# A change to a kernel

A Trainium2 kernel in raw Bass. Each change is traced through the code before it is run; then its result is given, and at the end why.

## The inputs

From the reference program:

~~~python
D_MODEL = 1024
BATCH = 1
SEQ = 256
DEPTH = 2
CHUNK = 64
HEAD_DIM = 64
ATTN_WIDTH = D_MODEL // 2
RWKV_WIDTH = D_MODEL - ATTN_WIDTH
N_Q_HEADS = ATTN_WIDTH // HEAD_DIM
N_KV_HEADS = 2
GQA_GROUP = N_Q_HEADS // N_KV_HEADS
KV_WIDTH = N_KV_HEADS * HEAD_DIM
WINDOW = 128
WINDOW_CHUNKS = WINDOW // CHUNK
N_RWKV_HEADS = RWKV_WIDTH // HEAD_DIM
DECAY_LORA = max(32, int(round(1.8 * D_MODEL ** 0.5 / 32)) * 32)
AAA_LORA = max(32, int(round(1.8 * D_MODEL ** 0.5 / 32)) * 32)
GATE_LORA = max(32, int(round(0.6 * D_MODEL ** 0.8 / 32)) * 32)
RWKV_LNX_EPS = 64e-5
PEER_HEADS = 8
PEER_TOPK = 16
N_SUBKEYS = 128
N_EXPERTS = N_SUBKEYS * N_SUBKEYS
PEER_HALF = 128
PEER_TOKEN_BLOCK = 128
PLE_DIM = 256
NORM_EPS = 1e-6
NEG_INF = -1e30
OFF_Q = 0
OFF_K = OFF_Q + ATTN_WIDTH
OFF_V = OFF_K + KV_WIDTH
OFF_RWKV = OFF_V + KV_WIDTH
RWKV_IN = 3 * RWKV_WIDTH + DECAY_LORA + AAA_LORA + GATE_LORA
IN_WIDTH = OFF_RWKV + RWKV_IN
kernel_name = "hybrid_swa_rwkv7_peer_block"
~~~

The reference program's inputs, by name, type and shape:

~~~text
x: float32 [1, 256, 1024]
p: float32 [2, 1, 256, 256]
norm_mix: float32 [2, 1024]
w_in: float32 [2, 1024, 2592]
b_in: float32 [2, 2592]
attn_sinks: float32 [2, 8]
attn_out_norm: float32 [2, 512]
rwkv_mu: float32 [2, 1824]
rwkv_w0: float32 [2, 512]
rwkv_w_up: float32 [2, 64, 512]
rwkv_a0: float32 [2, 512]
rwkv_a_up: float32 [2, 64, 512]
rwkv_g_up: float32 [2, 160, 512]
rwkv_k_k: float32 [2, 512]
rwkv_k_a: float32 [2, 512]
rwkv_r_k: float32 [2, 8, 64]
rwkv_lnx_w: float32 [2, 512]
rwkv_lnx_b: float32 [2, 512]
w_out: float32 [2, 1024, 1024]
norm_ffn: float32 [2, 1024]
peer_wq: float32 [2, 1024, 2048]
peer_keys: float32 [2, 2, 128, 128]
peer_u: float32 [2, 16384, 1024]
peer_v: float32 [2, 16384, 1024]
norm_ple: float32 [2, 1024]
ple_proj: float32 [2, 256, 1024]
ple_gate: float32 [2, 1024, 1024]
norm_final: float32 [1024]
~~~

## The kernel

This version passes the check below. Parts that the changes do not touch are left out, as marked.

~~~python
from contextlib import ExitStack
import numpy as np
import concourse.bass as bass
from concourse import mybir
F32 = mybir.dt.float32
F32R = mybir.dt.float32r
F16 = mybir.dt.float16
U32 = mybir.dt.uint32
ALU = mybir.AluOpType
ACT = mybir.ActivationFunctionType
AX = mybir.AxisListType
P = 128
DEPTH, SEQ, D = 2, 256, 1024
TB = SEQ // P
KT = D // P
CHUNK, HD, NH, NKV = 64, 64, 8, 2
NCHUNK = SEQ // CHUNK
EPS, LNX_EPS = 1e-6, 64e-5
EXP_MINUS_HALF = float(np.exp(-0.5))
SLOPES = [float(2.0 ** (-8.0 * (h + 1) / NH)) for h in range(NH)]
RW_TILES, IN_TILES = 15, 21
QKV_TILES, T_K, T_V = 6, 4, 5
T_LORA, T_GATE = 12, 13
PH, TOPK, NSUB = 8, 16, 128
HC = 2 * PH
SLOTS = PH * TOPK
STARTS, WIDTHS = (0, 48, 80), (48, 32, 48)
NQ, WIDEST = len(WIDTHS), max(WIDTHS)
HELD = WIDTHS[0] + WIDTHS[1]
JOINT = NSUB - HELD
GROUP = 8
NGROUPS = SEQ // GROUP
REP = 8
GATE_UP = 2.0 ** 15
A_EXP, A_TOP, A_LOOP = 32, 44, 48
RING, SLABW = 4, 2048
S_IN, S_LORA, S_OUT, S_WQ, S_PEER, S_PLE, S_LAST, S_ALL = 0, 11, 12, 16, 24, 152, 156, 160
S_UV, S_VV = S_PEER + HELD // 2, S_PEER + HELD // 2 + JOINT
DEEP = 4
N_PRE, N_ALL = 45, 311
WQ_DVE = 4
N_EARLY = N_PRE - (HC - WQ_DVE)
POOL_WQ = HC - WQ_DVE
POOL_U = A_LOOP
POOL_ALL = POOL_WQ + POOL_U
DVE_U, DVE_V, DVE_ALL = HELD - POOL_U, 2 * NSUB - HELD, N_ALL - POOL_ALL
C_UV, C_VV = HELD, HELD + 2 * JOINT
C_GMIX, C_GFFN, C_GPLE, C_BIN, C_MU = 0, 8, 16, 24, 45
C_W0, C_A0, C_KK, C_KA, C_RK, C_LNW, C_LNB, C_AN, C_SINK, C_KEYS = 60, 64, 68, 72, 76, 80, 84, 88, 92, 100
NVEC = C_KEYS + 2 * NSUB
K_ID, K_ONES, K_PMASK, K_LMASK, K_EYE, K_RESET, K_DIST0, K_DIST1, K_IOTA, K_IOTA16 = 0, 128, 256, 384, 768, 832, 1088, 1216, 1472, 1600
NCONST = 1616
LEVELS = 6
PT_BANKS, AOT_BANKS = (3, 0, 1, 2, 3, 0), (2, 3)
def fills(layer, n):
    per_layer = S_ALL // RING - (1 if n % RING else 0)
    return layer * per_layer + n // RING + 1
def place_of(s):
    return s % HELD
def half(c):
    return slice(64 * c, 64 * c + 64)
def side(h, c):
    return (c + h) % 2
def skewed(h):
    return h // 2 if h % 2 == 0 else (h // 2 + 2) % 4
TOK_BANKS = (0, 4, 6)
PROD_BANKS = (0, 1, 2, 3, 4, 5, 6, 7)
SCAN_ORDER = (0, 1, 2, 3, 5, 4, 7, 6)
B_SA, B_Y, B_RHS, B_ST = 0, 2, 4, 6
def two_groups(g):
    order = []
    for i in range(4):
        order += [(4 * g + i, 0), (4 * g + 4 + i, 1)]
    for i in range(4):
        order += [(4 * g + i, 1), (4 * g + 4 + i, 0)]
    return order
class Tile:
    def __init__(self, layer, slab, half, count, low, by_pool):
        self.layer, self.slab, self.half, self.count, self.low, self.by_pool = layer, slab, half, count, low, by_pool
def projection_tile(layer, stage, k):
    slab, first = {"in": (S_IN, 0), "out": (S_OUT, IN_TILES), "wq": (S_WQ, IN_TILES + KT), "ple": (S_PLE, N_PRE)}[stage]
    peer = stage == "ple"
    by_pool = stage == "wq" and k >= WQ_DVE
    low = layer * POOL_ALL + k - WQ_DVE if by_pool else layer * DVE_ALL + first + k + (DVE_U + DVE_V - POOL_WQ) * peer
    return Tile(layer, slab + k // 2, k % 2, layer * N_ALL + first + k + 2 * NSUB * peer, low, by_pool)
def hybrid_encoder(nc, x, w_slabs, peer_slabs, vecs, consts, p_t, g_final, out):
    with ExitStack() as ctx:
        def sem(name):
            return ctx.enter_context(nc.semaphore(name))
        first = (nc.sbuf_base + 31) // 32 * 8
        def place(name, at, shape, dt=F32):
            return nc.alloc_sbuf_tensor_at(name, [P] + shape, dt, offset=4 * (first + at))
        xres = place("xres", 0, [TB, D])
        hTh = place("hTh", 2048, [KT, SEQ], F32R)
        hTl = place("hTl", 4096, [KT, SEQ], F32R)
        ring = place("ring", 6144, [RING, SLABW])
        cst = place("cst", 14336, [NCONST])
        gate_sum = place("gate_sum", 16016, [WIDTHS[1], GROUP])
        vec = place("vec", 16400, [DEPTH, NVEC])
        pTh = place("pTh", 17120, [DEPTH, 2, SEQ], F32R)
        pTl = place("pTl", 18144, [DEPTH, 2, SEQ], F32R)
        stat = place("stat", 19168, [256])
        M = 19424
        high = place("high", M, [DEEP, D], F32R)
        low = place("low", M + DEEP * D, [DEEP, D], F32R)
        R = M + 8192
        zeros = place("zeros", R + 25088, [P])
        iota_half = place("iota_half", R + 25216, [NSUB], F16)
        praw = place("praw", R + 24064, [DEPTH, 2, SEQ])
        xn = place("xn", R, [TB, D])
        gfin = place("gfin", R + 6144, [D])
# ... lines 112 to 126 left out
        PX = (place("PX0", M + 4096, [TB * NH, CHUNK]), place("PX1", M + 7168, [TB * NH, CHUNK]))
        X = place("X", R + 9216, [TB * NH, CHUNK])
        XS = place("XS", R + 10240, [TB * NH, CHUNK])
        XT = place("XT", R + 21504, [TB * NH, CHUNK])
# ... lines 131 to 150 left out
        ST = place("ST", R + 20480, [2, 4, HD])
# ... lines 152 to 155 left out
        GA = place("GA", R, [HELD, SEQ])
        WH = place("WH", R + 20480, [2, SEQ], F32R)
        WL = place("WL", R + 20992, [2, SEQ], F32R)
# ... lines 159 to 179 left out
        PS = ctx.enter_context(nc.psum_tensor("PS", [P, 8, 512], F32))
# ... lines 181 to 197 left out
        filled = [sem(f"filled{i}") for i in range(RING)]
        part_hi, low_dve, low_pool, part_used = (sem(n) for n in ("part_hi", "low_dve", "low_pool", "part_used"))
        zeros_made = sem("zeros_made")
        sumsq, rms, xn_ready, xT_ps, hT_hi, hT_lo = (sem(n) for n in ("sumsq", "rms", "xn_ready", "xT_ps", "hT_hi", "hT_lo"))
        x_ready, out_ps, gate_ps = (sem(n) for n in ("x_ready", "out_ps", "gate_ps"))
        bq_ready, in_evac, r_mixed, r_scaled, mixed = (sem(n) for n in ("bq_ready", "in_evac", "r_mixed", "r_scaled", "mixed"))
        vtA_ps, vtA_ready, sc_ps, lg_made, nm_ready, p_ready = (sem(n) for n in ("vtA_ps", "vtA_ready", "sc_ps", "lg_made", "nm_ready", "p_ready"))
        pT_ps, pT_ready, pv_ps, ao_ready, ao_ssq, ao_ms, ao_rms, ao_normed, aoT_ps, yTa_hi, yTa_ready = (
            sem(n) for n in ("pT_ps", "pT_ready", "pv_ps", "ao_ready", "ao_ssq", "ao_ms", "ao_rms", "ao_normed", "aoT_ps", "yTa_hi", "yTa_ready"))
        lora_in, lora_ps, gates_ready, g_ready = (sem(n) for n in ("lora_in", "lora_ps", "gates_ready", "g_ready"))
        kk_ready = sem("kk_ready")
        sqk_ready, kss_ps, kss_max, knorm, rn_ps, csum_ready, decay_ready = (
            sem(n) for n in ("sqk_ready", "kss_ps", "kss_max", "knorm", "rn_ps", "csum_ready", "decay_ready"))
        rk_ready, bonus_ps, bonus_ready, bkt_ready, tok_ps, tok_ready = (
            sem(n) for n in ("rk_ready", "bonus_ps", "bonus_ready", "bkt_ready", "tok_ps", "tok_ready"))
        prod_ps, prod_ready, prod_raw, kprod_ready, m_ps, xm_ready, px_ready, xpt_ps, x_ps, x_made, xs_ps, xs_made = (
            sem(n) for n in ("prod_ps", "prod_ready", "prod_raw", "kprod_ready", "m_ps", "xm_ready", "px_ready", "xpt_ps", "x_ps", "x_made", "xs_ps", "xs_made"))
        rhs_ps, rhs_ready, sa_ps, sa_ready, y_ps, y_ready, st_ps, st_ready, wend_ready = (
            sem(n) for n in ("rhs_ps", "rhs_ready", "sa_ps", "sa_ready", "y_ps", "y_ready", "st_ps", "st_ready", "wend_ready"))
        yc_ready, ysq_ready, yv_ready, ystd, yn_ready, yT_ps, yg_ready, yTr_hi, yTr_ready = (
            sem(n) for n in ("yc_ready", "ysq_ready", "yv_ready", "ystd", "yn_ready", "yT_ps", "yg_ready", "yTr_hi", "yTr_ready"))
        q_ready, psc_ps, psc_ready = (sem(n) for n in ("q_ready", "psc_ps", "psc_ready"))
        bd_ready, bexp_ready, slot_ready, slot_ps, slot_T = (sem(n) for n in ("bd_ready", "bexp_ready", "slot_ready", "slot_ps", "slot_T"))
        parts_made, repeated = sem("parts_made"), sem("repeated")
        is_i2_made, hots_made, spread_ps, gates_summed, gated = (sem(n) for n in ("is_i2_made", "hots_made", "spread_ps", "gates_summed", "gated"))
        ga_ready, w_hi, w_lo, peer_ps = (sem(n) for n in ("ga_ready", "w_hi", "w_lo", "peer_ps"))
        sgm_ready, ple_sum = (sem(n) for n in ("sgm_ready", "ple_sum"))
        out_ready, out_done = sem("out_ready"), sem("out_done")
        dve_step, act_step, pool_step = sem("dve_step"), sem("act_step"), sem("pool_step")
        block = ctx.enter_context(nc.Block())
        def raw(slab, part):
            return ring[:, slab % RING, part * D:(part + 1) * D]
        c0 = [N_ALL * L + N_PRE for L in range(DEPTH)]
# ... lines 231 to 234 left out
        def _(sp):
# ... lines 236 to 238 left out
            def load(layer, n, src):
                sp.dma_start(ring[:, n % RING, :], src).then_inc(filled[n % RING], 16)
            def wait_free(L, n):
# ... lines 242 to 246 left out
                elif before < S_LORA:
                    sp.wait_ge(low_dve, projection_tile(Lb, "in", min(2 * before + 1, IN_TILES - 1)).low + 1)
                elif before < S_WQ:
                    sp.wait_ge(low_dve, projection_tile(Lb, "out", 2 * (before - S_OUT) + 1).low + 1)
                elif before < S_PEER:
                    tile = projection_tile(Lb, "wq", 2 * (before - S_WQ) + 1)
                    sp.wait_ge(low_pool if tile.by_pool else low_dve, tile.low + 1)
                elif before >= S_PLE:
                    sp.wait_ge(low_dve, projection_tile(Lb, "ple", 2 * (before - S_PLE) + 1).low + 1)
                else:
                    sp.wait_ge(low_dve, v0[L] + DVE_V - 2 * (S_PLE - 1 - before))
            for L in range(DEPTH):
# ... lines 259 to 279 left out
                with sp.Fori(0, (S_PLE - S_VV) // RING - 1) as i:
                    for j in range(RING):
                        sp.wait_ge(low_dve, v0[L] + 2 * JOINT + 2 * (RING * i + j) + 2)
                        load(L, j, peer_slabs[L, RING * i + (j + S_VV - S_PEER + RING)])
                for n in range(S_PLE, S_LAST + 1):
# ... lines 285 to 298 left out
            def link(ins):
                steps[0] += 1
                ins.then_inc(pool_step, 1)
                pool.wait_ge(pool_step, steps[0])
            def norm(r):
                for tb in range(TB):
                    pool.wait_ge(sumsq, TB * r + tb + 1)
                    link(pool.tensor_scalar(rstd[:, tb:tb + 1], ssq[:, tb:tb + 1], EPS, None, ALU.add))
                    pool.tensor_tensor(rstd[:, tb:tb + 1], rstd[:, tb:tb + 1], minus_half, ALU.pow).then_inc(rms, 1)
# ... lines 308 to 326 left out
                def split_tile(half, place, count, j):
                    pool.wait_ge(part_hi, count + 1)
                    b = (c0[L] + j) % DEEP
                    pool.tensor_tensor(low[:, b], ring[:, place, half * D:(half + 1) * D], high[:, b].bitcast(F32), ALU.subtract).then_inc(low_pool, 1)
# ... lines 331 to 336 left out
        def _(act):
            steps = [0]
            def link(ins):
                steps[0] += 1
                ins.then_inc(act_step, 1)
                act.wait_ge(act_step, steps[0])
            def split(tile):
                if tile.count >= DEEP:
                    act.wait_ge(part_used, tile.count - DEEP + 1)
                act.wait_ge(filled[tile.slab % RING], 16 * fills(tile.layer, tile.slab))
                act.copy(high[:, tile.count % DEEP], raw(tile.slab, tile.half)).then_inc(part_hi, 1)
# ... lines 348 to 361 left out
            for L in range(DEPTH):
                V = vec[:, L]
                def early():
                    if L:
                        for k in range(1, 3):
                            split(projection_tile(L, "in", k))
                    else:
                        split(projection_tile(L, "in", 0))
                        act.wait_ge(in_v, 16)
# ... lines 371 to 376 left out
                def exps(tb):
                    act.wait_ge(nm_ready, TB * L + tb + 1)
                    lg = lg1 if tb else lg0
                    for h in range(NH):
                        c = tb * NH + h
                        act.activation(lg[:, h], lg[:, h], ACT.Exp, bias=anm[:, c:c + 1], accum_out=arow[:, c:c + 1])
                    act.activation(asink[:, tb * NH:(tb + 1) * NH], asink[:, tb * NH:(tb + 1) * NH], ACT.Exp).then_inc(p_ready, 1)
                def evacuate_pT(n):
                    act.wait_ge(pT_ps, 6 * L + n + 1)
                    src = PS[:, PT_BANKS[n]]
                    if n < 2:
                        act.copy(PT0[:, 4 * n:4 * n + 4], src.rearrange("p (a b) -> p a b", a=4)).then_inc(pT_ready, 1)
                    else:
                        act.copy(PT1[:, 2 * (n - 2):2 * (n - 1)], src.rearrange("p (a c b) -> p a c b", a=2, c=2)).then_inc(pT_ready, 1)
# ... lines 391 to 449 left out
                def token_order(n):
                    act.wait_ge(tok_ps, 2 * (3 * L + n + 1))
                    act.copy((vtok, btok, ktok)[n][:], PS[:, TOK_BANKS[n]:TOK_BANKS[n] + 2]).then_inc(tok_ready, 1)
# ... lines 453 to 463 left out
                def second_copies(n0):
                    act.wait_ge(xs_ps, n0 + 2)
                    act.copy(pair(XS, 0), PS[:, 4:6, 0:4 * CHUNK]).then_inc(xs_made, 2)
                for lv in range(LEVELS - 1):
                    n0 = 4 * ((LEVELS - 1) * L + lv)
                    for g in (0, 2):
                        act.wait_ge(x_ps, n0 + g + 2)
                        act.copy(pair(X, g), PS[:, g:g + 2, 0:4 * CHUNK]).then_inc(x_made, 2)
                        if g == 0:
                            second_copies(n0)
# ... lines 474 to 477 left out
                def square(c):
                    act.wait_ge(yc_ready, NCHUNK * L + c + 1)
                    act.activation(quarter(ysq, c), quarter(yc, c), ACT.Square, scale=HD ** -0.5).then_inc(ysq_ready, 1)
                def root(c):
                    act.wait_ge(yv_ready, NCHUNK * L + c + 1)
                    act.activation(gvar[:, 4 * c:4 * c + 4], gvar[:, 4 * c:4 * c + 4], ACT.Sqrt).then_inc(ystd, 1)
# ... lines 484 to 495 left out
                for n in range(2):
                    split(projection_tile(L, "out", 4 + n))
                    act.wait_ge(yg_ready, 2 * L + n + 1)
                    act.copy(hTh[:, 4 + 2 * n:6 + 2 * n], ytmp[:, 2 * n:2 * n + 2]).then_inc(yTr_hi, 1)
                for k in range(6, KT):
                    split(projection_tile(L, "out", k))
                for k in range(2):
                    split(projection_tile(L, "wq", k))
                def rest():
                    for k in range(2, 4):
                        split(projection_tile(L, "wq", k))
                norm(3 * L + 1, V[:, C_GFFN:C_GFFN + KT], rest)
                act.activation(stat[:, 152:153], minus_half, ACT.Gelu)
                def split_tile(count, j, place, half, fill):
                    act.wait_ge(part_used, c0[L] + count - DEEP + 1)
                    act.wait_ge(filled[place], fill)
                    act.copy(high[:, (c0[L] + j) % DEEP], ring[:, place, half * D:(half + 1) * D]).then_inc(part_hi, 1)
                def split_u(i, j):
                    split_tile(8 * i + j, j, j // 2 % RING, j % 2, 16 * fills(L, S_PEER + j // 2) + 16 * i)
                def scores_out(m):
                    act.wait_ge(psc_ps, HC * L + m + 1)
                    act.copy(sc[:, :, m], PS[:, m % 4, 0:SEQ].rearrange("p (a b) -> p a b", a=TB)).then_inc(psc_ready, 1)
                for m in range(HC):
                    tile = projection_tile(L, "wq", m)
                    act.wait_ge(part_used, tile.count + 1)
                    act.copy(qT[:, m], PS[:, 4 + m % 4, 0:SEQ]).then_inc(q_ready, 1)
                    if m + 4 < HC:
# ... lines 523 to 527 left out
                scores_out(HC - 1)
                def gelu(place, j):
                    act.activation(GA[:, bass.ds(place, 1)], PS[:, 6 + j % 2:7 + j % 2, 0:SEQ], ACT.Gelu).then_inc(ga_ready, 1)
                def split_uv(i, j, v):
                    split_tile(2 * RING * i + (C_UV + 2 * j + v), 2 * j + v, j % RING, v, 16 * fills(L, S_UV + j) + 16 * i)
                def split_vv(i, j):
                    split_tile(8 * i + (C_VV + j), j, j // 2 % RING, j % 2, 16 * fills(L, S_VV + j // 2) + 16 * i)
                def split_w(s, place, j, v_before):
                    act.wait_ge(part_used, c0[L] + 1 + v_before)
                    act.copy(WH[:, j % 2:j % 2 + 1], GA[:, bass.ds(place, 1)]).then_inc(w_hi, 1)
                g0 = NGROUPS * NQ * L
                def repeat(g, group, b):
                    if L or not isinstance(g, int) or g > 1:
                        act.wait_ge(hots_made, g0 - 1 + g)
                    tokens = bass.ds(GROUP * group, GROUP)
                    act.copy(repeats[:, b], decoded[:, :, tokens].unsqueeze(3).broadcast_to([P, 4, GROUP, REP])).then_inc(repeated, 1)
# ... lines 544 to 555 left out
                        act.wait_ge(bd_ready, TB * (L + 1))
                        act.activation(slot[:, 2], slot[:, 2], ACT.Exp).then_inc(bexp_ready, 1)
                    if e == A_TOP:
                        act.wait_ge(parts_made, L + 1)
                        repeat(0, 0, 0)
                        repeat(1, 1, 1)
                for e in range(A_LOOP, HELD):
                    if e < HELD - 4:
                        split_u((e + DEEP) // 8, (e + DEEP) % 8)
                    else:
                        split_uv(0, (e - HELD + 4) // 2, (e - HELD + 4) % 2)
                    gelu(e, e)
                    repeat(e - A_LOOP + 2, (e - A_LOOP + 2) % NGROUPS, e % 2)
                act.wait_ge(gated, NGROUPS * (NQ * L + 1))
                split_w(0, 0, 0, 0)
                def step(i, j, s, spreading=True):
                    act.wait_ge(w_lo, NSUB * L + 1 + s)
                    split_uv(i, j + 2, 0)
                    gelu(s, j)
                    split_w(s + 1, s + 1, j + 1, C_UV + 2 * s - 1)
                    split_uv(i, j + 2, 1)
                    if spreading:
                        repeat(s + (NGROUPS + 2), (s + 2) % NGROUPS if isinstance(s, int) else s + 2, j % 2)
                with act.Fori(0, NGROUPS // RING - 1) as i:
                    for j in range(RING):
                        step(i, j, RING * i + j)
                for s in range(NGROUPS - RING, JOINT - 2):
                    step(s // RING, s % RING, s, s < NGROUPS)
                for s in range(JOINT - 2, JOINT):
                    act.wait_ge(w_lo, NSUB * L + 1 + s)
                    act.wait_ge(part_used, c0[L] + C_UV + 2 * s + 1)
                    gelu(s, s)
                    if s + 1 == STARTS[1]:
                        act.wait_ge(gated, NGROUPS * (NQ * L + 2))
                    split_w(s + 1, s + 1, s + 1, C_UV + 2 * s - 1)
                    for n in ((0,), (1, 2))[s - JOINT + 2]:
                        split_vv(0, n)
                def late(n, i, j, place, more=True, again=False):
                    split_w(n, place, j + 1, C_VV - 1 + n)
                    if more:
                        split_vv(i, j + 3)
                    if again:
                        repeat(n + (2 * NGROUPS + 2), n + 2, j % 2)
                with act.Fori(0, NGROUPS // 8 - 1) as i:
                    for j in range(8):
                        late(8 * i + j, i, j, 8 * i + (j + JOINT + 1), again=True)
                for n in range(NGROUPS - 8, NGROUPS):
# ... lines 603 to 613 left out
                for k in range(KT):
                    act.wait_ge(xT_ps, 4 * (3 * L + 2) + k // 2 + 1)
                    act.activation(hTh[:, k], PS[:, k // 2, (k % 2) * SEQ:(k % 2 + 1) * SEQ], ACT.Identity, scale=V[:, C_GPLE + k:C_GPLE + k + 1]).then_inc(hT_hi, 1)
                norm(3 * L + 2, None)
                for k in range(5, 10):
                    split(projection_tile(L, "ple", k))
                act.activation(ahead, minus_half, ACT.Sigmoid)
                for n in range(4):
# ... lines 622 to 625 left out
                    else:
                        act.wait_ge(part_used, projection_tile(L, "ple", KT + 1).count + 1)
                    act.wait_ge(rms, TB * (3 * L + 2) + n // 2 + 1)
                    act.activation(sgm[:, n // 2, (n % 2) * 512:(n % 2 + 1) * 512], PS[:, n], ACT.Sigmoid, scale=rstd[:, n // 2:n // 2 + 1]).then_inc(sgm_ready, 1)
            norm(3 * DEPTH, None)
        @block.vector
        def _(dve):
            steps = [0]
            def link(ins):
                steps[0] += 1
                ins.then_inc(dve_step, 1)
                dve.wait_ge(dve_step, steps[0])
            def split(tile):
                dve.wait_ge(part_hi, tile.count + 1)
                b = tile.count % DEEP
                dve.tensor_tensor(low[:, b], raw(tile.slab, tile.half), high[:, b].bitcast(F32), ALU.subtract).then_inc(low_dve, 1)
            def norm(r, gain, meanwhile=None):
                for tb in range(TB):
                    dve.wait_ge(rms, TB * r + tb + 1)
                    dve.tensor_scalar(xn[:, tb], xres[:, tb], rstd[:, tb:tb + 1], None, ALU.mult).then_inc(xn_ready, 1)
                if meanwhile:
                    meanwhile()
                transposed_lows(r, gain)
            def transposed_lows(r, gain):
                for k in range(KT):
                    dve.wait_ge(hT_hi, KT * r + k // 2 * 2 + 2)
                    dve.scalar_tensor_tensor(hTl[:, k], PS[:, k // 2, (k % 2) * SEQ:(k % 2 + 1) * SEQ], gain[:, k:k + 1],
                                             hTh[:, k].bitcast(F32), ALU.mult, ALU.subtract).then_inc(hT_lo, 1)
            def bc(col, n):
                return col.unsqueeze(2).broadcast_to([P, col.shape[1], n])
            for L in range(DEPTH):
                V = vec[:, L]
                def early():
                    if L:
                        split(projection_tile(L, "in", 1))
                    else:
                        split(projection_tile(L, "in", 0))
                        dve.wait_ge(in_v, 16)
# ... lines 664 to 676 left out
                def logits(tb, h0, h1, banks):
                    nk = P * (tb + 1)
                    dist = cst[:, K_DIST1:K_DIST1 + nk] if tb else cst[:, K_DIST0:K_DIST0 + nk]
                    for h in range(h0, h1):
                        at, per = (h - h0) * nk, 512 // nk
                        src = PS[:, banks[(h - h0) // per], at % 512:at % 512 + nk]
                        ins = dve.scalar_tensor_tensor((lg1 if tb else lg0)[:, h], dist, -SLOPES[h], src, ALU.mult, ALU.add)
                    ins.then_inc(lg_made, 1)
                def maxima(tb):
                    c = slice(tb * NH, (tb + 1) * NH)
                    link(dve.tensor_reduce(amax[:, c], (lg1 if tb else lg0)[:], AX.X, ALU.max))
                    link(dve.tensor_tensor(amax[:, c], amax[:, c], sinks, ALU.max))
                    dve.tensor_scalar(anm[:, c], amax[:, c], -1.0, None, ALU.mult)
                    dve.tensor_tensor(asink[:, c], sinks, amax[:, c], ALU.subtract).then_inc(nm_ready, 1)
# ... lines 691 to 774 left out
                def product(n):
                    dve.wait_ge(prod_ps, 8 * L + n + 1)
                    s, q = 8 * (n // 2 % 2) + n % 2, n // 4
                    dve.tensor_tensor(prods[:, s:s + 7:2, 2 * q:2 * q + 2].rearrange("p s j b -> p s (j b)"),
                                      PS[:, PROD_BANKS[n]].rearrange("p (s b) -> p s b", s=4), pm, ALU.mult).then_inc(prod_ready, 1)
# ... lines 780 to 794 left out
                def second_copies(lv):
                    dve.wait_ge(xs_ps, 4 * ((LEVELS - 1) * L + lv) + 4)
                    dve.tensor_copy(pair(XS, 2), PS[:, 6:8, 0:4 * CHUNK]).then_inc(xs_made, 2)
# ... lines 798 to 891 left out
                def split_tile(count, j, place, half):
                    dve.wait_ge(part_hi, c0[L] + 1 + count)
                    b = (c0[L] + j) % DEEP
                    dve.tensor_tensor(low[:, b], ring[:, place, half * D:(half + 1) * D], high[:, b].bitcast(F32), ALU.subtract).then_inc(low_dve, 1)
                def top16(rows, values, vals, idx):
                    first, second = slice(0, 8), slice(8, 16)
# ... lines 898 to 942 left out
                def one_hots(g, b, chunk):
                    if L or not isinstance(g, int) or g > 1:
                        dve.wait_ge(spread_ps, g0 - 1 + g)
                    dve.wait_ge(repeated, g0 + 1 + g)
                    start, width = STARTS[chunk], WIDTHS[chunk]
                    iotas = iota_half[:].rearrange("p (a c) -> p a c", c=REP)
                    dve.tensor_tensor(is_i2[:, b, :, 0:width].rearrange("p t (a c) -> p t a c", c=REP),
                                      iotas[:, start // REP:(start + width) // REP].unsqueeze(1).broadcast_to([P, GROUP, width // REP, REP]),
                                      repeats[:, b, 1].unsqueeze(2).broadcast_to([P, GROUP, width // REP, REP]), ALU.is_equal).then_inc(is_i2_made, 1)
                    dve.tensor_tensor(hot1[:, b].rearrange("p t (a c) -> p t a c", c=REP),
                                      iotas.unsqueeze(1).broadcast_to([P, GROUP, NSUB // REP, REP]),
                                      repeats[:, b, 0].unsqueeze(2).broadcast_to([P, GROUP, NSUB // REP, REP]), ALU.is_equal)
                    dve.wait_ge(is_i2_made, g0 + 1 + g)
                    dve.tensor_tensor(hot2[:, b, :, :, 0:width].rearrange("p q t (a c) -> p q t a c", c=REP),
                                      is_i2[:, b, :, 0:width].rearrange("p t (a c) -> p t a c", c=REP).unsqueeze(1).broadcast_to([P, 2, GROUP, width // REP, REP]),
                                      repeats[:, b, 2:4].unsqueeze(3).broadcast_to([P, 2, GROUP, width // REP, REP]), ALU.mult).then_inc(hots_made, 1)
                def apply_gates(g, group, b, chunk):
                    start, width = place_of(STARTS[chunk]), WIDTHS[chunk]
                    acts = GA[:, start:start + width, bass.ds(GROUP * group, GROUP)]
                    if chunk == 1:
                        dve.wait_ge(gates_summed, NGROUPS * (L - 1) + 1 + g)
                        dve.scalar_tensor_tensor(acts, acts, 1 / GATE_UP, gate_sum[:], ALU.mult, ALU.mult).then_inc(gated, 1)
                    else:
                        dve.wait_ge(spread_ps, g0 + 1 + g)
                        dve.scalar_tensor_tensor(acts, acts, 1 / GATE_UP, PS[:, 4 + b, 0:GROUP * width].rearrange("p (t i) -> p i t", t=GROUP), ALU.mult, ALU.mult).then_inc(gated, 1)
                def sum_gates(g, b):
                    dve.wait_ge(spread_ps, g0 + 1 + g)
                    dve.tensor_reduce(gate_sum[:], PS[:, 4 + b].rearrange("p (t q i) -> p i t q", t=GROUP, q=2), AX.X, ALU.add).then_inc(gates_summed, 1)
                def split_w(s, place, j):
                    dve.wait_ge(w_hi, NSUB * L + 1 + s)
                    dve.tensor_tensor(WL[:, j % 2:j % 2 + 1], GA[:, bass.ds(place, 1)], WH[:, j % 2:j % 2 + 1].bitcast(F32), ALU.subtract).then_inc(w_lo, 1)
                def split_uv(s, j, v):
                    split_tile(2 * s + (C_UV + v), 2 * j + v, j % RING, v)
                def split_vv(n, j):
                    split_tile(n + C_VV, j, j // 2 % RING, j % 2)
                def split_u(e):
                    split_tile(e, e, e // 2 % RING, e % 2)
                one_hots(0, 0, 0)
                for e in range(POOL_U, POOL_U + 2):
                    split_u(e)
                dve.wait_ge(ga_ready, NSUB * L + STARTS[1])
                def first_chunk(g, b, last=False):
                    one_hots(g + 1, (b + 1) % 2, int(last))
                    apply_gates(g, g, b, 0)
                for e in range(A_LOOP, HELD):
                    if e < HELD - 2:
                        split_u(e + 2)
                    first_chunk(e - A_LOOP, e % 2, e == HELD - 1)
                split_uv(0, 0, 0)
                split_uv(0, 0, 1)
                split_w(0, 0, 0)
                def step(s, j, group, chunk, last=False):
                    one_hots(s + (NGROUPS + 1), (j + 1) % 2, chunk + last)
                    split_uv(s + 1, j + 1, 0)
                    sum_gates(s + NGROUPS, j % 2)
                    split_uv(s + 1, j + 1, 1)
                    apply_gates(s + NGROUPS, group, j % 2, chunk)
                    split_w(s + 1, s + 1, j + 1)
                dve.wait_ge(ga_ready, NSUB * L + STARTS[2])
                with dve.Fori(0, NGROUPS // RING - 1) as i:
                    for j in range(RING):
                        step(RING * i + j, j, RING * i + j, 1)
                for s in range(NGROUPS - RING, NGROUPS):
                    step(s, s % RING, s, 1, s == NGROUPS - 1)
                for s in range(NGROUPS, JOINT - 1):
                    split_uv(s + 1, s % RING + 1, 0)
                    split_uv(s + 1, s % RING + 1, 1)
                    split_w(s + 1, s + 1, s + 1)
                split_vv(0, 0)
                split_w(JOINT, JOINT, JOINT)
                dve.wait_ge(ga_ready, NSUB * (L + 1))
                def last_chunk(n, j, place, last=False):
                    split_vv(n + 1, j + 1)
                    if not last:
                        one_hots(n + (2 * NGROUPS + 1), (j + 1) % 2, 2)
                    apply_gates(n + 2 * NGROUPS, n, j % 2, 2)
                    split_w(n + (JOINT + 1), place, j + 1)
                with dve.Fori(0, NGROUPS // 8 - 1) as i:
                    for j in range(8):
                        last_chunk(8 * i + j, j, 8 * i + (j + JOINT + 1))
                for j in range(8):
                    n = NGROUPS - 8 + j
                    last_chunk(n, j, place_of(n + JOINT + 1), j == 7)
                with dve.Fori(NGROUPS // 8, HELD // 8 - 1) as i:
                    for j in range(8):
# ... lines 1028 to 1060 left out
        def _(pe):
# ... lines 1062 to 1075 left out
            def keep_warm(bank, n):
                for _ in range(n):
                    mm(PS[:, bank].rearrange("p (a b) -> p a b", a=4), nil, nil512, start=True, stop=True)
            def channel_rows(tile, dst, norm=None):
                pe.wait_ge(low_pool if tile.by_pool else low_dve, tile.low + 1)
                b, n = tile.count % DEEP, 0
                for k in range(KT):
                    if norm is not None:
                        pe.wait_ge(hT_lo, KT * norm + k + 1)
                    ks = slice(k * P, (k + 1) * P)
                    for w, h in ((high, hTh), (high, hTl), (low, hTh)):
                        ins = mm(dst, w[:, b, ks], h[:, k], start=n == 0, stop=n == 3 * KT - 1)
                        n += 1
                ins.then_inc(part_used, 1)
            def token_rows(L, stage, k0, hi, lo, ktiles, bank0, norm=None, first=True, last=True):
                for k in range(ktiles):
                    tile = projection_tile(L, stage, k0 + k)
                    pe.wait_ge(low_dve, tile.low + 1)
                    if norm is not None:
                        pe.wait_ge(hT_lo, KT * (norm + 1))
                    b = tile.count % DEEP
                    for tb in range(TB):
                        for c, (h, w) in enumerate(((hi, high), (hi, low), (lo, high))):
                            for s in range(2):
                                ins = mm(PS[:, bank0 + 2 * tb + s], h[:, k, tb * P:(tb + 1) * P], w[:, b, s * 512:(s + 1) * 512],
                                         start=first and k == 0 and c == 0, stop=last and k == ktiles - 1 and c == 2)
                    ins.then_inc(part_used, 1)
            def block_after_block(L, stage, k0, hi, lo, done):
                tiles = [projection_tile(L, stage, k0 + k) for k in range(2)]
                pe.wait_ge(low_dve, tiles[1].low + 1)
                for n in range(4):
                    rows, cols = slice(n // 2 * P, (n // 2 + 1) * P), slice(n % 2 * 512, (n % 2 + 1) * 512)
# ... lines 1108 to 1119 left out
            for L in range(DEPTH):
                V = vec[:, L]
                norm(3 * L)
                def scores(tb, h0, h1, banks):
                    nk = P * (tb + 1)
                    for h in range(h0, h1):
                        r = slice(64 * (h // 4), 64 * (h // 4) + 64)
                        at, per = (h - h0) * nk, 512 // nk
                        ins = mm(PS[:, banks[(h - h0) // per], at % 512:at % 512 + nk], aT[r, h % 4, tb * P:(tb + 1) * P], aT[r, T_K, 0:nk],
                                 start=True, stop=True)
                    ins.then_inc(sc_ps, 1)
# ... lines 1131 to 1204 left out
                def gate_products(t):
                    for n in range(2):
                        at = 512 * (n + 1) + t * P
                        ins = mm(PS[:, 2 + t // 2, (t % 2) * SEQ:(t % 2 + 1) * SEQ], w[:, at:at + P], xg_s[:, n], start=n == 0, stop=n == 1)
                    if t == 3:
                        ins.then_inc(lora_ps, 1)
# ... lines 1211 to 1221 left out
                def token_order(n, src):
                    for c in range(NCHUNK):
                        for h in range(NH):
                            o, r = c // 2 * 256 + h // 2 * HD, half(h % 2)
                            ins = mm(PS[half(side(h, c)), TOK_BANKS[n] + h % 2, o:o + HD], src[r, h // 2, 64 * c:64 * c + 64], ident[r, r], start=True, stop=True)
                            if c == NCHUNK - 1 and h >= NH - 2:
                                ins.then_inc(tok_ps, 1)
# ... lines 1229 to 1238 left out
                def chunk_products(q, u):
                    for i in range(4):
                        for odd, c in ((0, 0), (1, 0), (0, 1), (1, 1)):
                            h, r = 2 * i + odd, half(odd)
                            ins = mm(PS[half(side(h, c)), PROD_BANKS[4 * q + 2 * u + odd], i * P:(i + 1) * P],
                                     (bt, kt)[q][r, i, u * P + 64 * c:u * P + 64 * c + 64], ar[r, i, u, :, half(c)], start=True, stop=True)
                            if i == 3 and c == 1:
                                ins.then_inc(prod_ps, 1)
# ... lines 1247 to 1257 left out
                def columns(s):
                    return slice(CHUNK * (s % 4), CHUNK * (s % 4 + 1))
                def scan(bank, c, left, right, start, stop, done=None):
                    for n, h in enumerate(SCAN_ORDER):
                        o = (skewed(h) % 2) * HD
                        out = half(h % 2) if bank == B_ST else half(side(h, c))
                        ins = mm(PS[out, bank + skewed(h) // 2, o:o + HD], left(h), right(h), start=start and h // 2 % 2 == 0, stop=stop,
                                 skip_group_check=True)
                        if done is not None and n >= 6:
                            ins.then_inc(done, 1)
# ... lines 1268 to 1273 left out
                def values(c):
                    scan(B_RHS, c, product(2, c), token(vtok, c), True, c == 0, None if c else rhs_ps)
                def new_state(c):
                    scan(B_ST, c, token(ktok, c), token(vtok, c), True, False)
                ends_group = lambda g, s, c: (s, c) in ((4 * g + 3, 1), (4 * g + 7, 0))
                x0 = 4 * (LEVELS - 1) * L
                def level_product(i):
                    for g in (0, 2):
                        pe.wait_ge(x_made, 4 * i + (x0 + g + 2))
                        mm(PS[:, g, 0:CHUNK], nil, nil[:, 0:CHUNK], start=True, stop=True)
                        for s, c in two_groups(g):
                            ins = mm(PS[half(1 - c), s // 4, columns(s)], Mone[half(c), s], X[half(c), s], start=True, stop=True)
                            if ends_group(g, s, c):
                                ins.then_inc(m_ps, 1)
                for g in (0, 2):
                    pe.wait_ge(prod_raw, 4 * L + g + 2)
                    pe.wait_ge(xm_ready, 8 * L + g + 2)
                    for s, c in two_groups(g):
                        ins = mm(PS[half(c), s // 4, columns(s)], XT[half(c), s], ident[half(c), half(c)], start=True, stop=True)
                        if ends_group(g, s, c):
                            ins.then_inc(x_ps, 1)
                        ins = mm(PS[half(1 - c), 4 + s // 4, columns(s)], ident[half(c), half(c)], XT[half(c), s], start=True, stop=True)
                        if ends_group(g, s, c):
                            ins.then_inc(xs_ps, 1)
                with pe.Fori(0, LEVELS - 2) as i:
                    level_product(i)
                    for g in (0, 2):
                        pe.wait_ge(px_ready, 4 * i + (x0 + g + 2))
                        mm(PS[:, g, 0:CHUNK], nil, nil[:, 0:CHUNK], start=True, stop=True)
                        for s, c in two_groups(g):
                            o = half(1 - c)
                            ins = mm(PS[half(c), s // 4, columns(s)], XS[o, s], PX[L][o, s], start=True, stop=True)
                            if ends_group(g, s, c):
                                ins.then_inc(x_ps, 1)
                            ins = mm(PS[o, 4 + s // 4, columns(s)], PX[L][o, s], XS[o, s], start=True, stop=True)
                            if ends_group(g, s, c):
                                ins.then_inc(xs_ps, 1)
                level_product(LEVELS - 2)
                pe.wait_ge(prod_ready, 4 * (L + 1))
                pe.wait_ge(kprod_ready, 2 * (L + 1))
                pe.wait_ge(xs_made, x0 + 4 * (LEVELS - 1))
                values(0)
                new_state(0)
                for g in (0, 2):
                    pe.wait_ge(px_ready, x0 + 4 * (LEVELS - 2) + g + 2)
                    for s, c in two_groups(g):
                        ins = mm(PS[half(c), s // 4, columns(s)], PX[L][half(1 - c), s], XS[half(1 - c), s], start=True, stop=True)
                        if ends_group(g, s, c):
                            ins.then_inc(xpt_ps, 1)
                pe.wait_ge(xm_ready, 8 * (L + 1))
                for c in range(NCHUNK):
                    if c:
# ... lines 1326 to 1340 left out
                def transpose_y(tb, done=None):
                    pe.wait_ge(yn_ready, NCHUNK * L + 2 * tb + 2)
                    for h in (0, 2, 4, 6, 1, 3, 5, 7):
                        for c in (2 * tb, 2 * tb + 1):
                            r, t = half(side(h, c)), h // 2
                            o = (c % 2) * 256 + skewed(h) * HD
                            ins = mm(PS[half(h % 2), 4 + c % 2, t * P + tb * CHUNK:t * P + (tb + 1) * CHUNK], yc[r, tb, o:o + HD], ident[r, r], start=True, stop=True)
                            if done is not None and h == 7:
                                ins.then_inc(done, 1)
# ... lines 1350 to 1360 left out
                def key_scores(m):
                    pe.wait_ge(q_ready, HC * L + m + 1)
                    if m >= 4:
                        pe.wait_ge(psc_ready, HC * L + m - 3)
                    keys = V[:, C_KEYS + (m % 2) * NSUB:C_KEYS + (m % 2 + 1) * NSUB]
                    for tb in range(TB):
                        ins = mm(PS[:, m % 4, tb * P:(tb + 1) * P], qT[:, m, tb * P:(tb + 1) * P], keys, start=True, stop=True)
                    ins.then_inc(psc_ps, 1)
# ... lines 1369 to 1374 left out
                key_scores(HC - 1)
                pe.wait_ge(psc_ready, HC * (L + 1))
                for n in range(4):
                    mm(PS[:, n].rearrange("p (a b) -> p a b", a=4), nil, nil512, start=True, stop=False, skip_group_check=True)
                g0 = NGROUPS * NQ * L
                def hidden(e, j, b, second=False, by_dve=False):
                    if second:
                        pe.wait_ge(low_dve, v0[L] + 1 + 2 * (e - HELD))
                    elif by_dve:
                        pe.wait_ge(low_dve, d0[L] + 1 + (e - POOL_U))
                    else:
                        pe.wait_ge(low_pool, u0[L] + 1 + e)
                    if L or not isinstance(e, int) or e > 1:
                        pe.wait_ge(ga_ready, NSUB * L - 1 + e)
                    b, n = (c0[L] + b) % DEEP, 0
                    for k in range(KT):
                        ks = slice(k * P, (k + 1) * P)
                        for u, h in ((high, hTh), (high, hTl), (low, hTh)):
                            ins = mm(PS[:, 6 + j % 2, 0:SEQ], u[:, b, ks], h[:, k], start=n == 0, stop=n == 3 * KT - 1)
                            n += 1
                    ins.then_inc(part_used, 1)
                def spread(g, b, chunk):
                    width = WIDTHS[chunk]
                    pe.wait_ge(hots_made, g0 + 1 + g)
                    if L or not isinstance(g, int) or g > 1:
                        pe.wait_ge(gated, g0 - 1 + g)
                    for t in range(GROUP):
                        if chunk == 1:
                            at = 2 * t * width
                            ins = mm(PS[:, 4 + b, at:at + 2 * width], hot1[:, b, t], hot2[:, b, :, t, 0:width], start=True, stop=True)
                            continue
# ... lines 1406 to 1408 left out
                def spend(e, j, b, low_sem, low_count):
                    pe.wait_ge(low_sem, low_count)
                    pe.wait_ge(w_lo, NSUB * L + 1 + e)
                    b = (c0[L] + b) % DEEP
                    for tb in range(TB):
                        for w, v in ((WH, high), (WH, low), (WL, high)):
                            for s in range(2):
                                ins = mm(PS[:, 2 * tb + s], w[:, j % 2, tb * P:(tb + 1) * P], v[:, b, s * 512:(s + 1) * 512],
                                         start=False, stop=False, skip_group_check=True)
                    ins.then_inc(part_used, 1)
                for e in range(4):
                    hidden(e, e, e)
# ... lines 1421 to 1492 left out
def lay_out(a):
    f = np.float32
    A, RW = 768, 1824
    w_in, b_in = np.asarray(a["w_in"]), np.asarray(a["b_in"])
    q_order = np.concatenate([np.concatenate([np.arange(HD) + HD * t, np.arange(HD) + HD * (t + 4)]) for t in range(4)])
    def in_tiles(m):
        pad = np.zeros(m.shape[:-1] + (RW_TILES * P - RW,), f)
        return np.concatenate([m[..., q_order], m[..., 512:A], m[..., A:A + RW], pad], -1)
    def column_slabs(w):
        n = w.shape[1] // P
        s = w.reshape(KT, P, n, P).transpose(2, 1, 0, 3).reshape(n, P, D)
        if n % 2:
            s = np.concatenate([s, np.zeros((1, P, D), f)])
        return s.reshape(-1, 2, P, D).transpose(0, 2, 1, 3).reshape(-1, P, SLABW)
    def row_slabs(w):
        return w.reshape(-1, 2, P, D).transpose(0, 2, 1, 3).reshape(-1, P, SLABW)
    def cols(v):
        return v.reshape(-1, P).T
    slabs, vecs, peer = [], [], []
    for L in range(DEPTH):
# ... lines 1513 to 1538 left out
def kernel(**inputs):
# ... lines 1540 to 1543 left out
    for name, v in lay_out(inputs).items():
        v = np.ascontiguousarray(v)
        arrays[f"in_{name}"] = v
        args.append(nc.dram_tensor(f"in_{name}", v.shape, mybir.dt.from_np(v.dtype), kind="ExternalInput").ap())
    out = nc.dram_tensor("out", (P, TB, D), F32, kind="ExternalOutput").ap()
# ... lines 1549 to 1552 left out
~~~

## The check

Each version is built for the chip and then run in the instruction-level simulator with its race detector on. The run must end, and the outputs must be finite and agree with the reference within bounds. A version can fail by a data race, a semaphore race, a deadlock, NaN or inf, wrong values, a read of memory that it has not written, or a refusal by the build. The simulator fills memory that was never written with NaN and refuses most reads of bytes that still belong to an earlier tile.

## Change 1, to the kernel above

~~~diff
--- before.py
+++ after.py
@@ -93,6 +93,7 @@
         xres = place("xres", 0, [TB, D])
         hTh = place("hTh", 2048, [KT, SEQ], F32R)
         hTl = place("hTl", 4096, [KT, SEQ], F32R)
+        hT = place("hT", 2048, [2, KT, SEQ], F32R)
         ring = place("ring", 6144, [RING, SLABW])
         cst = place("cst", 14336, [NCONST])
         gate_sum = place("gate_sum", 16016, [WIDTHS[1], GROUP])
@@ -210,8 +211,8 @@
             sem(n) for n in ("sqk_ready", "kss_ps", "kss_max", "knorm", "rn_ps", "csum_ready", "decay_ready"))
         rk_ready, bonus_ps, bonus_ready, bkt_ready, tok_ps, tok_ready = (
             sem(n) for n in ("rk_ready", "bonus_ps", "bonus_ready", "bkt_ready", "tok_ps", "tok_ready"))
-        prod_ps, prod_ready, prod_raw, kprod_ready, m_ps, xm_ready, px_ready, xpt_ps, x_ps, x_made, xs_ps, xs_made = (
-            sem(n) for n in ("prod_ps", "prod_ready", "prod_raw", "kprod_ready", "m_ps", "xm_ready", "px_ready", "xpt_ps", "x_ps", "x_made", "xs_ps", "xs_made"))
+        h_summed, prod_ps, prod_ready, prod_raw, kprod_ready, m_ps, xm_ready, px_ready, xpt_ps, x_ps, x_made, xs_ps, xs_made = (
+            sem(n) for n in ("h_summed", "prod_ps", "prod_ready", "prod_raw", "kprod_ready", "m_ps", "xm_ready", "px_ready", "xpt_ps", "x_ps", "x_made", "xs_ps", "xs_made"))
         rhs_ps, rhs_ready, sa_ps, sa_ready, y_ps, y_ready, st_ps, st_ready, wend_ready = (
             sem(n) for n in ("rhs_ps", "rhs_ready", "sa_ps", "sa_ready", "y_ps", "y_ready", "st_ps", "st_ready", "wend_ready"))
         yc_ready, ysq_ready, yv_ready, ystd, yn_ready, yT_ps, yg_ready, yTr_hi, yTr_ready = (
@@ -568,12 +569,15 @@
                     repeat(e - A_LOOP + 2, (e - A_LOOP + 2) % NGROUPS, e % 2)
                 act.wait_ge(gated, NGROUPS * (NQ * L + 1))
                 split_w(0, 0, 0, 0)
+                def gelu_sum(s):
+                    act.activation(GA[:, bass.ds(s, 1)], GA[:, bass.ds(s, 1)], ACT.Gelu).then_inc(ga_ready, 1)
                 def step(i, j, s, spreading=True):
                     act.wait_ge(w_lo, NSUB * L + 1 + s)
                     split_uv(i, j + 2, 0)
-                    gelu(s, j)
                     split_w(s + 1, s + 1, j + 1, C_UV + 2 * s - 1)
+                    act.wait_ge(h_summed, JOINT * L + 1 + s)
                     split_uv(i, j + 2, 1)
+                    gelu_sum(s)
                     if spreading:
                         repeat(s + (NGROUPS + 2), (s + 2) % NGROUPS if isinstance(s, int) else s + 2, j % 2)
                 with act.Fori(0, NGROUPS // RING - 1) as i:
@@ -583,8 +587,8 @@
                     step(s // RING, s % RING, s, s < NGROUPS)
                 for s in range(JOINT - 2, JOINT):
                     act.wait_ge(w_lo, NSUB * L + 1 + s)
-                    act.wait_ge(part_used, c0[L] + C_UV + 2 * s + 1)
-                    gelu(s, s)
+                    act.wait_ge(h_summed, JOINT * L + 1 + s)
+                    gelu_sum(s)
                     if s + 1 == STARTS[1]:
                         act.wait_ge(gated, NGROUPS * (NQ * L + 2))
                     split_w(s + 1, s + 1, s + 1, C_UV + 2 * s - 1)
@@ -991,12 +995,17 @@
                 split_uv(0, 0, 0)
                 split_uv(0, 0, 1)
                 split_w(0, 0, 0)
+                def sum_hidden(s, j):
+                    dve.tensor_reduce(GA[:, bass.ds(s, 1)].rearrange("p a b -> p (a b)"), PS[:, 6 + j % 2].rearrange("p (q i) -> p i q", q=2),
+                                      AX.X, ALU.add).then_inc(h_summed, 1)
                 def step(s, j, group, chunk, last=False):
                     one_hots(s + (NGROUPS + 1), (j + 1) % 2, chunk + last)
                     split_uv(s + 1, j + 1, 0)
                     sum_gates(s + NGROUPS, j % 2)
                     split_uv(s + 1, j + 1, 1)
+                    dve.wait_ge(part_used, c0[L] + (C_UV + 1) + 2 * s)
                     apply_gates(s + NGROUPS, group, j % 2, chunk)
+                    sum_hidden(s, j)
                     split_w(s + 1, s + 1, j + 1)
                 dve.wait_ge(ga_ready, NSUB * L + STARTS[2])
                 with dve.Fori(0, NGROUPS // RING - 1) as i:
@@ -1006,9 +1015,13 @@
                     step(s, s % RING, s, 1, s == NGROUPS - 1)
                 for s in range(NGROUPS, JOINT - 1):
                     split_uv(s + 1, s % RING + 1, 0)
+                    dve.wait_ge(part_used, c0[L] + (C_UV + 1) + 2 * s)
                     split_uv(s + 1, s % RING + 1, 1)
+                    sum_hidden(s, s)
                     split_w(s + 1, s + 1, s + 1)
+                dve.wait_ge(part_used, c0[L] + (C_UV + 1) + 2 * (JOINT - 1))
                 split_vv(0, 0)
+                sum_hidden(JOINT - 1, JOINT - 1)
                 split_w(JOINT, JOINT, JOINT)
                 dve.wait_ge(ga_ready, NSUB * (L + 1))
                 def last_chunk(n, j, place, last=False):
@@ -1387,6 +1400,17 @@
                     if L or not isinstance(e, int) or e > 1:
                         pe.wait_ge(ga_ready, NSUB * L - 1 + e)
                     b, n = (c0[L] + b) % DEEP, 0
+                    if second:
+                        for k in range(KT):
+                            ks = slice(k * P, (k + 1) * P)
+                            if k:
+                                mm(PS[:, 6 + j % 2, 0:SEQ], low[:, b, ks], hTh[:, k], start=False, stop=False, skip_group_check=True)
+                            ins = mm(PS[:, 6 + j % 2].rearrange("p (a b) -> p a b", a=2), high[:, b, ks], hT[:, :, k],
+                                     start=k == 0, stop=k == KT - 1, skip_group_check=True)
+                            if k == 0:
+                                mm(PS[:, 6 + j % 2, 0:SEQ], low[:, b, ks], hTh[:, k], start=False, stop=False, skip_group_check=True)
+                        ins.then_inc(part_used, 1)
+                        return
                     for k in range(KT):
                         ks = slice(k * P, (k + 1) * P)
                         for u, h in ((high, hTh), (high, hTl), (low, hTh)):
~~~

### Trace

1. The hunks in order.
 - `hT = place("hT", 2048, [2, KT, SEQ], F32R)`: a new SBUF name at words 2048 to 6143.
 - Semaphore `h_summed` is added.
 - ACT `step`: `gelu(s, j)` from PSUM goes; `gelu_sum(s)` works in place on `GA[s]` after `split_w`, a wait on `h_summed` and the second `split_uv`.
 - ACT tail, s = 46, 47: the `part_used` wait becomes an `h_summed` wait, and gelu becomes `gelu_sum`.
 - DVE: `sum_hidden` reduces bank 6 + j%2 into `GA[s]`; waits on `part_used` are added in `step`, the middle loop and before `split_vv(0, 0)`.
 - PE `hidden` with `second`: a 512-column product against `hT` plus a 256-column `low` product.

2. Constants. HELD = 48+32 = 80, JOINT = 48, NGROUPS = 32, C_UV = 80, C_VV = 176. Joint step s spends place s and computes the hidden unit 80+s into place s.

3. Does `hT` name the right bytes? `hTh` is words 2048 to 4095 and `hTl` 4096 to 6143, each KT*SEQ = 2048 words. `hT[:, 0]` is `hTh` and `hT[:, 1]` is `hTl`. `hT[:, :, k]` is [P, 2, 256] with steps 2048 and 1, all in one partition. Both parts are written before the first-pass `hidden` reads them under the old names. The kernel already places names over each other (`xn` at R, `GA` at R). No space is added.

4. Accumulation bits. At k = 0 the wide product runs first with `start=True` over the full 512 columns. By the Trainium skill's PSUM page, this clears the bank's bits and overwrites, setting all 512 bits. The k = 0 `low` product then adds to columns 0:256. For k = 1 to 7 `low` comes first with `start=False`, onto set bits, then the wide product adds. Columns 0:256 hold high·hTh + low·hTh, and 256:512 hold high·hTl. Their sum has the same three terms as before. The output is 512 fp32, exactly one bank, and the moving operand is 512 wide, which is allowed. `ins` at the end is the wide product of k = 7, the last issued; matmuls complete in program order, so `part_used` covers both kinds.

5. When is hidden s done in `part_used`? The buffer order is u then v per s, so hidden s brings it to c0+81+2s and spend s to c0+82+2s. The DVE wait is c0+(C_UV+1)+2s = c0+81+2s: s=0 gives 81, s=20 gives 121, and s=47 (written out) 81+94 = 175. All match hidden s. ACT's old first `split_uv(i, j+2, 0)` waited on count 84+2s-4+1 = 81+2s, which agrees.

6. Can the bank be overwritten before DVE reads it? `hidden` for e = 80+s waits `ga_ready` at 128L-1+80+s, which is met by the gelu of s-2. That `gelu_sum` comes after `h_summed` s-1, so after `sum_hidden(s-2)`. Bank 6+s%2 is free. For s = 0 and 1 the old gelus of e = 78 and 79 must be done, by counts 79 and 80. While DVE reads one bank, PE may write the other; spread banks 4 and 5 and spend banks 0 to 3 are apart. Gelu no longer reads PSUM in these steps, so no ACT read collides.

7. Who else touches `GA[s]`? ACT copied it to `WH` before `w_hi` reached 1+s, and DVE `split_w(s)` waited for that count, so ACT's read precedes `sum_hidden(s)`. DVE's own read for `WL` precedes the write in its queue. Is this same-engine write-after-read enough? The queue is strict FIFO, and the next DVE op does not start until the pipe empties; the page's warning concerns read-after-write. This is a write over an old read, with other DVE instructions between them in a step. The hazard is not of the measured kind. PE reads `WH` and `WL`, never `GA`.

8. `gelu_sum(s)` reads and writes `GA[s]` after `h_summed` >= 48L+1+s. The DVE count: Fori 7×4 gives s = 0 to 27, then 28 to 31, 32 to 46 and 47, totalling 48. Layer 1 begins at 48. ACT's waits run 28+18+2 = 48 as well, with s 28 to 45 then 46, 47. Next DVE access to places 0..47 is `last_chunk`, after `ga_ready` >= 128(L+1). `apply_gates` with chunk 1 works on places 48..79, disjoint from s < 48.

9. Deadlock, s = 0. DVE does `one_hots(33)`, whose repeat ACT issued at e = 79; `split_uv(1, ..)` needs part_hi of tiles issued earlier by ACT (e = 78, 79). DVE then waits for hidden 0, which needs `low_dve` from `split_uv(0,0,0)`, done. After `sum_hidden(0)` comes `split_w(1)`, needing `w_hi` of 1. ACT step 0 gives that copy before its new `h_summed` wait. Good: the copy was kept ahead of the wait.

10. Middle trip, s = 20. ACT waits `w_lo` 21 (DVE step 19), splits u of 22 after hidden 20, copies `WH` 21 after spend 19, waits `h_summed` 21, then splits v of 22 after spend 20. DVE step 20 needs part_hi for both tiles of 21, which ACT issued in step 19, and repeat 53, also step 19. Its `sum_gates(52)` needs spread 52: hots from DVE step 19 and gated up to group 50, from step 18. So hidden 20 and spread 52 need nothing from DVE later than step 19, and gelu only of 18. The spread calls in PE's joint loop are left out. A spread 53 ahead of hidden 20 would still be served, since `one_hots(53)` opens DVE step 20 and `gated` 52 comes from step 19. No cycle appears.

11. Tail. ACT s=46 waits `h_summed` 47 before `split_w(47)`; DVE's s=46 issues `sum_hidden(46)` before its own `split_w(47)`. It needs v of 47, which ACT splits at s=45. Then DVE waits hidden 47 (175) and part_hi for `split_vv(0,0)`. ACT issues that at s=46, needing part_used 176-4+1 = 173, hidden 46. Hidden 47 needs `ga_ready` 126, gelu of 45. `sum_hidden(47)` frees ACT at s=47, which then waits gated 64, already complete from DVE s=31. Closed.

12. Does the removed ACT `part_used` wait leave something uncovered? It guarded a PSUM read that no longer exists; `split_vv` and `split_w` carry their own waits.

13. Operand legality. `tensor_reduce` has one PSUM input, [P, 256, 2], and output [P, 256] in SBUF after merging a size-1 dim with a contiguous 256. The fp32 start is aligned. Activation SBUF to SBUF is plain. The runtime `bass.ds` on `GA` is used already; the merge on it is new but contiguous. Semaphores printed number below the 256 on the core, of which some are reserved.

14. Each new semaphore wait is on a counter raised by one engine only (`part_used` PE, `h_summed` DVE), never cleared in the printed code. Other users of columns 256:512 of banks 6 and 7 in left-out PE lines cannot be judged; bank-level ordering already forbade strangers there while hidden groups ran.

15. Forecast: it passes. The riskiest new access is DVE's `sum_hidden` write to `GA[s]`, closed by `dve.wait_ge(w_hi, NSUB * L + 1 + s)` for ACT's read and by the queue for DVE's own. The bank reuse closes with `pe.wait_ge(ga_ready, NSUB * L - 1 + e)`. The residual doubt is in the unseen PE joint loop and in the builder's treatment of the merged dynamic pattern.

Verdict before the run: it passes the check (chance of passing: 82 in 100).

### Result

The version read memory that it had not written, or went out of bounds.

~~~text
RuntimeError: Attempt to read data for sbuf tensor hT_52 (id: 9) accessed memory that's potentially conflicting with
  - hTh_50 (line 92, 
~~~

## Trying a fix

The message, cut after "(line 92,", refuses a read through `hT_52` (id 9) because its bytes conflict with `hTh_50`; that line belongs to the `hTh_50` entry and is likely the shared allocation call in `place`. Change 1 adds `hT` as a third allocation at words 2048 to 6143, over `hTh` (2048 to 4095) and `hTl` (4096 to 6143). The printed writes go through the old names, as in `act.copy(hTh[:, 4 + 2 * n:6 + 2 * n], ...)` and `scalar_tensor_tensor(hTl[:, k], ...)`. The joint `hidden` then reads `hT[:, :, k]`, a tensor that nothing has written. Equal addresses do not pass ownership. A repair must write and read under one allocation. Making `hTh` and `hTl` slices of `hT` does this once for every use and keeps the 512-column product. No other new name is placed.

~~~diff
--- before.py
+++ after.py
@@ -92,7 +92,6 @@
             return nc.alloc_sbuf_tensor_at(name, [P] + shape, dt, offset=4 * (first + at))
         xres = place("xres", 0, [TB, D])
-        hTh = place("hTh", 2048, [KT, SEQ], F32R)
-        hTl = place("hTl", 4096, [KT, SEQ], F32R)
         hT = place("hT", 2048, [2, KT, SEQ], F32R)
+        hTh, hTl = hT[:, 0], hT[:, 1]
         ring = place("ring", 6144, [RING, SLABW])
         cst = place("cst", 14336, [NCONST])
~~~

All writes and reads now name one tensor, so the joint product meets bytes that its own allocation wrote. Addresses, the total of 4096 words and all counts stay. Printed uses only slice, and slices of slices already serve for `V`. A left-out use that needs a tensor rather than a view could refuse. The later `sum_hidden` steps had perhaps not run, so a second fault there is possible, but their waits and bank order recount correctly. Chance of passing: 85 in 100.

The patched version failed with a data race.

~~~text
RaceCondition: Single-core race (core 0)
WRITE(GA_110) without proper synchronization with prior op READ(GA_110) which is DVE instruction #959, but this WRITE is only synchronized with DVE instructions through #958.
Prior Instruction I-5917 : DVE TensorTensor wait:S[w_hi]>=33 out=[dt.float32r@WL_112_set:[[512, 128], [1, 256]]] in=[dt.float32@GA_110_set+8192:[[20480, 128], [1, 256]], dt.float32@WH_111_set:[[512, 128], [1, 256]]] op=AluOpType.subtract  update:S[w_lo]++1
Current Instruction I-5923 : DVE TensorReduce out=[dt.float32@GA_110_set+8192:[[20480, 128], [1, 256]]] in=[dt.float32@PS_set+3072:[[4096, 128], [1, 256], [256, 2]]] op=AluOpType.add axis=AxisListType.X  update:S[h_summed]++1
~~~

### A second try, on top of the first

The first fault is gone: reads through `hT` are accepted, and a race that it hid now shows. Prior I-5917, DVE #959 by the message, waits for `w_hi` 33 and reads `GA` at element 8192 = 32·256, so it is `split_w(32)` of layer 0. Current I-5923, `sum_hidden(32)`, overwrites that place and is synchronized only through #958. In `step`, `one_hots` waits on `is_i2_made`, raised by DVE after `split_w(s)`, which orders s = 0 to 31. The middle loop, s = 32 to 46, and s = 47 have no such wait; their `part_used` wait covers hidden s, before spend s consumes `WL`. Trace step 7 trusted the queue. Waiting inside `sum_hidden` for `w_lo` at `NSUB * L + 1 + s` covers all three callers.

~~~diff
--- before.py
+++ after.py
@@ -996,4 +996,5 @@
                 split_w(0, 0, 0)
                 def sum_hidden(s, j):
+                    dve.wait_ge(w_lo, NSUB * L + 1 + s)
                     dve.tensor_reduce(GA[:, bass.ds(s, 1)].rearrange("p a b -> p (a b)"), PS[:, 6 + j % 2].rearrange("p (q i) -> p i q", q=2),
                                       AX.X, ALU.add).then_inc(h_summed, 1)
~~~

`split_w(s)` raises `w_lo` to 128L+1+s and always precedes `sum_hidden(s)` in the DVE queue, so the wait is met without another engine and closes the read for s = 32 to 47. The next increment is DVE's own, after the wait, so no semaphore race follows. The moving count has the form already used for `w_hi`. What remains is a race or a numeric fault later than s = 32, though bank reuse and the tail counts hold when recounted. Chance of passing: 88 in 100.

The patched version passed the check.

The pass confirms both repairs together. The patched version was not run on a chip. The `w_lo` wait supplies the order that the race report asked for. For s = 0 to 31 it repeats what `is_i2_made` already gives, so a wait before the calls in the middle loop and at `JOINT - 1` is another place. No part of the change is given up. The first try's "their waits and bank order recount correctly" holds for the counts and the bank order only: the waits lacked one for DVE's own read of `GA[s]` at s = 32 to 47.

## Why change 1 failed

The rule for the first fault is in the check's text: most reads of bytes that still belong to an earlier tile are refused. Before the change `hidden` read each half under the name that wrote it. The views keep addresses and instructions the same, so for this fault only the checker objects. The address arithmetic in the code shows that a chip would read the intended bytes (not run).

The race report gives the second rule: a write like `sum_hidden`'s, over bytes that the same engine read earlier, needs a wait or an explicit drain that covers the read, and DVE's queue order does not count as one. Before the change ACT's gelu wrote `GA[s]`, after `act.wait_ge(w_lo, NSUB * L + 1 + s)`. The change moved the first overwrite to DVE and left that wait on ACT.

The trace in hindsight. Step 3 went wrong. It asked whether `hT` names the right bytes and closed on "Both parts are written before the first-pass `hidden` reads them under the old names", then on the kernel placing names over each other. One of its examples, `xn`, is written under its own name before use, in DVE `norm`. Searching the printed code for a write to `hT` would have found none.

Step 7, repeated in step 15, let the queue and pipe drain order a read of `GA[s]` before a later DVE write, and the second run refused exactly that. It counted "other DVE instructions between them in a step" as help without asking which of them carries a wait that covers the read. `one_hots` does, and the middle loop has no `one_hots`. The Trainium skill's VectorE page says that an instruction which is not held starts earlier; its measured stale case is read-after-write. The counts in steps 5, 6, 8 and 11 hold on recount.

To carry over. When a raw Bass change allocates a second name over live bytes, look for a write under that same name before its first read, and make one name a view of the other where both stay live. When a write moves to another engine, check that a wait on that engine covers every earlier read of the bytes, that engine's own reads included, and add one only where none does.
